# A change to a kernel

A Trainium2 kernel in raw Bass. Each change is traced through the code before it is run; then its result is given, and at the end why.

## The inputs

From the reference program:

~~~python
D_MODEL = 1024
BATCH = 1
SEQ = 512
DEPTH = 1
GRID_W = 64
NA_HEADS = 8
NA_HEAD_DIM = 64
NA_WIDTH = NA_HEADS * NA_HEAD_DIM
NA_WIN_ROWS = 8
NA_WIN_COLS = 16
DIFF_HEADS = 4
DIFF_HEAD_DIM = 64
DIFF_V_DIM = 2 * DIFF_HEAD_DIM
DIFF_QK = DIFF_HEADS * 2 * DIFF_HEAD_DIM
DIFF_WIDTH = DIFF_HEADS * DIFF_V_DIM
MIX_WIDTH = NA_WIDTH + DIFF_WIDTH
IN_WIDTH = 3 * NA_WIDTH + 2 * DIFF_QK + DIFF_WIDTH
IN_SPLITS = (NA_WIDTH, 2 * NA_WIDTH, 3 * NA_WIDTH, 3 * NA_WIDTH + DIFF_QK, 3 * NA_WIDTH + 2 * DIFF_QK)
ATTN_BLOCK = 128
T5_BUCKETS = 32
T5_MAX_DIST = 128
PEER_HEADS = 8
PEER_NKEYS = 128
PEER_N = PEER_NKEYS * PEER_NKEYS
PEER_DKEY = 256
PEER_TOPK = 16
PEER_CHUNK = 128
LN_EPS = 1e-5
DN_ALPHA = (2.0 * DEPTH) ** 0.25
DN_BETA = (8.0 * DEPTH) ** -0.25
NEG_BIG = -1e30
kernel_name = "hybrid_natten_diffattn_peer_encoder"
_drawn_inputs = setup_inputs
def setup_inputs(seed: int = 0) -> dict:
    key = jax.random.key(seed)
    ks = jax.random.split(key, 24)
    nrm = jax.random.normal
    f32 = jnp.float32
    d = D_MODEL
    return {
        "x": nrm(ks[0], (BATCH, SEQ, d), f32),
        "c": nrm(ks[1], (BATCH, d), f32),
        "w_ada": nrm(ks[2], (DEPTH, d, 6 * d), f32) * (0.2 * d ** -0.5),
        "b_ada": nrm(ks[3], (DEPTH, 6 * d), f32) * 0.01,
        "w_in": nrm(ks[4], (DEPTH, d, IN_WIDTH), f32) * d ** -0.5,
        "w_out": nrm(ks[5], (DEPTH, MIX_WIDTH, d), f32) * (MIX_WIDTH ** -0.5 * DN_BETA),
        "na_rpb": nrm(ks[6], (DEPTH, NA_HEADS, 2 * NA_WIN_ROWS - 1, 2 * NA_WIN_COLS - 1), f32) * 0.1,
        "t5_bias": nrm(ks[7], (T5_BUCKETS, DIFF_HEADS), f32) * 0.1,
        "lambda_q1": nrm(ks[8], (DEPTH, DIFF_HEAD_DIM), f32) * 0.1,
        "lambda_k1": nrm(ks[9], (DEPTH, DIFF_HEAD_DIM), f32) * 0.1,
        "lambda_q2": nrm(ks[10], (DEPTH, DIFF_HEAD_DIM), f32) * 0.1,
        "lambda_k2": nrm(ks[11], (DEPTH, DIFF_HEAD_DIM), f32) * 0.1,
        "diff_subln": 1.0 + 0.02 * nrm(ks[12], (DEPTH, DIFF_V_DIM), f32),
        "ln1_g": 1.0 + 0.02 * nrm(ks[13], (DEPTH, d), f32),
        "ln1_b": 0.02 * nrm(ks[14], (DEPTH, d), f32),
        "w_query": nrm(ks[15], (DEPTH, d, PEER_HEADS * PEER_DKEY), f32) * d ** -0.5,
        "sub_keys": nrm(ks[16], (DEPTH, 2, PEER_NKEYS, PEER_DKEY // 2), f32) * (PEER_DKEY // 2) ** -0.5,
        "expert_down": nrm(ks[17], (DEPTH, PEER_N, d), f32) * d ** -0.5,
        "expert_up": nrm(ks[18], (DEPTH, PEER_N, d), f32) * DN_BETA,
        "ln2_g": 1.0 + 0.02 * nrm(ks[19], (DEPTH, d), f32),
        "ln2_b": 0.02 * nrm(ks[20], (DEPTH, d), f32),
    }
def setup_inputs(seed=0):
    import zlib
    import numpy as np
    out = dict(_drawn_inputs(seed))
    spreads = {}
    factors = {'na_rpb': 2.71,
     'lambda_k1': 4.971,
     'lambda_q2': 5.427,
     'diff_subln': 2.797,
     'ln2_g': 2.835,
     'ln2_b': 2.949}
    for name, (base, spread) in spreads.items():
        noise = np.random.default_rng([zlib.crc32(name.encode()), seed]).standard_normal(out[name].shape)
        drawn = base * np.exp(spread * noise) if base else spread * noise
        out[name] = __import__('jax').numpy.asarray(drawn.astype(out[name].dtype))
    for name, factor in factors.items():
        out[name] = (out[name] * factor).astype(out[name].dtype)
    return out
~~~

## The kernel

This version passes the check below. Parts that the changes do not touch are left out, as marked.

~~~python
import math
from contextlib import ExitStack
import numpy as np
import concourse.bass as bass
from concourse import mybir
F32 = mybir.dt.float32
U32 = mybir.dt.uint32
ALU = mybir.AluOpType
ACT = mybir.ActivationFunctionType
AX_X = mybir.AxisListType.X
P = 128
D = 1024
SEQ = 512
TILES = SEQ // P
KB = D // P
HALF = 512
GRID_W = 64
GRID_H = SEQ // GRID_W
NA_HEADS, DH = 8, 64
WIN_ROWS, WIN_COLS = 8, 16
RPB_R, RPB_C = 2 * WIN_ROWS - 1, 2 * WIN_COLS - 1
DIFF_HEADS = 4
# ... lines 23 to 28 left out
REMOVED = -3.4e38
T5_SPAN = SEQ + 3 * (P // 8)
T5_COPIES = P // GRID_H
COLS = P // GRID_H
OCTET = 8 * GRID_H
# ... lines 34 to 40 stand in the diff
ADA_CHUNKS, IN_CHUNKS = 12, 6
ADA_FIRST = 4
IN_ORDER = [2, 5, 3, 4, 0, 1]
ADA_ON_DVE = [KB, KB, 5, 5]
# ... lines 45 to 48 left out
HEAD_ORDER = [0, 1, 8, 2, 3, 9, 4, 5, 10, 6, 7, 11]
ATT = [(t, h) for t in range(TILES) for h in HEAD_ORDER]
# ... lines 51 to 54 left out
QUERY_SLOT = [1, 0, 1, 0]
# ... lines 56 to 58 left out
def maps_of(a):
    return 1 if ATT[a][1] < NA_HEADS else 2
NA_TABLE = [0, 1, 1, 0]
NA_LOAD = [0, 1, 1, 2]
def key_blocks(a):
    return WINDOW // P if ATT[a][1] < NA_HEADS else SEQ // P
# ... lines 65 to 67 left out
def phase_a_groups():
    g = [("cols", ()), ("rpb_cols", ())]
# ... lines 70 to 76 left out
    for a in range(len(ATT) + 3):
        if a < len(ATT):
            g += [("scores", (a, m)) for m in range(maps_of(a))]
        if 2 <= a < len(ATT) + 2:
            g += [("probs_t", (a - 2,))]
        if a >= 3:
            g += [("values", (a - 3,))]
# ... lines 84 to 92 left out
HEAD_AT = [(t, h) for pair in range(2) for half in range(2) for t in (2 * pair, 2 * pair + 1)
# ... lines 94 to 103 left out
def query_step(slot):
    for c, t, first in QUERY_AT:
        if first <= slot < first + 4 * KB:
            return c, t, (slot - first) // KB, (slot - first) % KB
    return None
def group_at(slot):
    if slot in KEYS_AT:
        return ("key_scores", KEYS_AT[slot])
    if slot in U_AT:
        return ("u_t", U_AT[slot])
    step = query_step(slot)
    return ("query", (step[0], step[2], step[1], 2)) if step and step[3] == KB - 1 else None
# ... lines 116 to 125 stand in the diff
def gather_order():
    order = []
    for at in range(SETS + UP_LAG):
        order += [("down", at)] if at < SETS else []
        order += [("up", at - UP_LAG)] if at >= UP_LAG else []
    return order
# ... lines 132 to 151 left out
FIRST_PROJ = INDEX[("proj", (STREAM.index(("proj", IN_ORDER[0])), IN_ORDER[0], 0))]
LAST_PROJ = INDEX[("proj", (STREAM.index(("proj", IN_ORDER[-1])), IN_ORDER[-1], 3))]
LAST_ADA = INDEX[("ada", (STREAM.index(("ada", ADA_CHUNKS - 1)), ADA_CHUNKS - 1, 0))]
EVAC = [evacuated(g) for g in range(len(GROUPS))]
EVACS_DVE = sum(on_dve for on_dve, _ in EVAC)
EVACS_ACT = len(EVAC) - EVACS_DVE
MAPS_BEFORE = [sum(maps_of(b) for b in range(a)) for a in range(len(ATT) + 1)]
DIFFS_BEFORE = [sum(maps_of(b) == 2 for b in range(a)) for a in range(len(ATT) + 1)]
def build(nc, x, c, w_ada, b_ada, w_in, w_out, na_rpb, t5_bias, lambda_q1, lambda_k1, lambda_q2,
# ... lines 161 to 163 left out
    with ctx:
        def sb(name, shape, dt=F32):
            return ctx.enter_context(nc.sbuf_tensor(name, shape, dt))
        def sem(name):
            return ctx.enter_context(nc.semaphore(name))
        x_sb = sb("x_sb", [P, TILES, D])
        region_q, region_w = 16 * HALF, WSLOTS * KB * HALF
        big = sb("big", [P, region_q + region_w + 2 * D + KB * SEQ + 4096])
        at = region_q + region_w
        ln_tmp = big[:, at:at + 2 * D].rearrange("p (a d) -> p a d", a=2)
        region_h = big[:, at + 2 * D:at + 2 * D + KB * SEQ]
        misc = big[:, at + 2 * D + KB * SEQ:at + 2 * D + KB * SEQ + 4096]
# ... lines 176 to 178 left out
        ident = sb("ident", [P, P])
# ... lines 180 to 182 left out
        small = sb("small", [P, 64])
        stats = sb("stats", [P, 2, 6])
        cols = sb("cols", [P, 3 * KB])
# ... lines 186 to 190 left out
        mixed = region_h[:, :].rearrange("p (t d) -> p t d", t=TILES)
        first_sum = region_h[:, 0:ADA_FIRST * HALF].rearrange("p (i n) -> p i n", i=ADA_FIRST)
        pool_sum = region_h[:, ADA_FIRST * HALF:(ADA_FIRST + 2) * HALF].rearrange("p (i n) -> p i n", i=2)
        pool_tmp = region_h[:, (ADA_FIRST + 2) * HALF:(ADA_FIRST + 3) * HALF]
        ln2_rows = mods[:, 1:3, :]
        qk_t = region_qw[:, 0:16 * HALF].rearrange("p (b s) -> p b s", s=HALF)
        na_stage = region_qw[:, 0:2 * NA_ROW].rearrange("p (g n) -> p g n", g=2)
        t5_place_sb = region_qw[0:T5_BUCKETS, 4096:4096 + D]
        rpb_t = region_qw[0:T5_BUCKETS, 5120:5120 + NA_HEADS * RPB_R]
# ... lines 200 to 207 left out
        w_flat = [big[:, region_q + i * KB * HALF:region_q + (i + 1) * KB * HALF] for i in range(WSLOTS)]
        w_slot = [w.rearrange("p (k n) -> p k n", k=KB) for w in w_flat]
        t5_bias_sb = w_flat[T5_SLOT][:, 0:DIFF_HEADS * T5_SPAN].rearrange("p (h j) -> p h j", h=DIFF_HEADS)
        v_beside = w_flat[T5_SLOT][:, 3072:4096].rearrange("p (i d) -> p i d", i=2)
        places = [region_v[:, i, :] for i in range(4)]
        for slot in (T5_SLOT,) + tuple(OUT_SLOT):
            places += [w_flat[slot][:, i * D:(i + 1) * D] for i in range(4)]
        na_place_sb = mods[0:T5_BUCKETS, 0:2, :].rearrange("p t (e m) -> p (t e) m", m=2 * P)
        na_bias = w_flat[NA_SLOT].rearrange("p (i o h s) -> p i o h s", i=2, h=NA_HEADS, o=4)
        v_sb = region_v
        u_sb = region_h[:, :].rearrange("p (t d) -> p t d", t=TILES)
        x_norm = region_v
        ada_sum = misc[:, 0:1024].rearrange("p (r n) -> p r n", r=2)
        ones = misc[:, 3072:3200]
        t5_line = misc[0:DIFF_HEADS * T5_COPIES, 1024:2048]
# ... lines 223 to 228 stand in the diff
        match = misc[:, 3072:3584].rearrange("p (a k e) -> p a k e", a=2, k=TOPK)
        cand = misc[:, 3072:3328]
        top_v = misc[:, 3584:3616].rearrange("p (a k) -> p a k", a=2)
        top_i = misc[:, 3616:3648].bitcast(U32).rearrange("p (a k) -> p a k", a=2)
# ... lines 233 to 238 left out
        gate_exps = misc[:, 3808:3840].rearrange("p (r k) -> p r k", r=2)
        acts = misc[:, 3840:3872].rearrange("p (r k) -> p r k", r=2)
        weights = misc[:, 3872:3904].rearrange("p (r k) -> p r k", r=2)
        gate_sum = misc[:, 3904:3906]
# ... lines 243 to 249 stand in the diff
        var4 = small[:, 36:40]
        rstd4 = small[:, 40:44]
        neg_half = small[:, 44:48]
# ... lines 253 to 265 stand in the diff
        mod_ps = pair[3][:, 0:2 * KB]
        spare_bank = pair[3][:, HALF:D]
        na_scr = nc.dram_tensor("na_scr", [GRID_W * 4 * NA_ROW], F32, kind="Internal")
        t5_scr = nc.dram_tensor("t5_scr", [DIFF_HEADS * T5_COPIES * D], F32, kind="Internal")
# ... lines 270 to 283 left out
        pe_group = sem("pe_group")
        act_evac = sem("act_evac")
        dve_evac = sem("dve_evac")
# ... lines 287 to 300 left out
        dve_step = sem("dve_step")
        pool_step = sem("pool_step")
        var_ready = sem("var_ready")
        rstd_ready = sem("rstd_ready")
        exp_done = sem("exp_done")
# ... lines 306 to 312 stand in the diff
        ln_var = sem("ln_var")
        ln_dev = sem("ln_dev")
        u_copied = sem("u_copied")
        dot_done = sem("dot_done")
# ... lines 317 to 319 left out
        diag_done = sem("diag_done")
        up_done = sem("up_done")
        sums_read = sem("sums_read")
        var2_ready = sem("var2_ready")
# ... lines 324 to 330 stand in the diff
            sp.dma_start(rows_nat[0:KB, :], c.rearrange("a (k p) -> (a k) p", p=P)).then_inc(cols_in, 16)
            sp.dma_start(rows_nat[KB:3 * KB, :], b_ada[0, 0:2 * D].rearrange("(k p) -> k p", p=P)).then_inc(cols_in, 16)
            sp.dma_start(rpb_nat, na_rpb[0].rearrange("h r c -> (h r) c")).then_inc(rpb_in, 16)
            for r in range(GRID_H):
                sp.dma_start(x_sb[r::GRID_H, :, :], x[0, r * GRID_W:(r + 1) * GRID_W, :]
# ... lines 336 to 340 left out
            def chunk_used(n):
# ... lines 342 to 346 left out
                else:
                    sp.wait_ge(pe_group, INDEX[("proj", (n, i, 3))] + 1)
            def load_chunk(n):
                kind, i = STREAM[n]
                src = (w_ada if kind == "ada" else w_in)[0, :, i * HALF:(i + 1) * HALF]
# ... lines 352 to 360 left out
            sp.wait_ge(pe_group, INDEX[("na_table", (3,))] + 1)
# ... lines 362 to 369 left out
            def load_na_bias(i, t):
                for r in range(GRID_H):
                    sp.dma_start(na_bias[r::GRID_H, i, :, :, :].rearrange("p o h s -> p (o h) s"),
                                 bass.AP(na_scr, t * COLS * 4 * NA_ROW + (GRID_H - 1 - r) * 8,
                                         [[4 * NA_ROW, COLS], [RPB_R * 8, 4 * NA_HEADS], [1, OCTET]]))\
# ... lines 375 to 382 left out
            for r in range(GRID_H):
                sp.dma_start(t5_bias_sb[r::GRID_H, :, :],
                             bass.AP(t5_scr, (GRID_H - 1 - r) * GRID_W + COLS - 1,
                                     [[D - 1, COLS], [T5_COPIES * D, DIFF_HEADS], [1, T5_SPAN]])).then_inc(t5_bias_in, 16)
            chunk_used(last_chunk[QUERY_SLOT[0]])
            sp.dma_start(w_slot[QUERY_SLOT[0]], w_query[0, :, 0:HALF].rearrange("(k p) n -> p k n", p=P))\
              .then_inc(w_in_slot[QUERY_SLOT[0]], 16)
            for i, slot in reversed(list(enumerate(OUT_SLOT))):
                chunk_used(last_chunk[slot])
                sp.dma_start(w_slot[slot], w_out[0, :, i * HALF:(i + 1) * HALF]
                             .rearrange("(k p) n -> p k n", p=P)).then_inc(w_in_slot[slot], 16)
            sp.wait_ge(dve_evac, EVAC[INDEX[("scores", (ATT.index((0, NA_HEADS - 1)), 0))]][1])
            load_na_bias(0, 3)
            sp.wait_ge(dve_evac, EVAC[INDEX[("scores", (len(ATT) - 1, maps_of(len(ATT) - 1) - 1))]][1])
# ... lines 397 to 400 left out
            def load_query(c, last_use):
                sp.wait_ge(pe_group, INDEX[last_use] + 1)
# ... lines 403 to 413 left out
            for t in range(TILES):
                sp.wait_ge(y_ready, t + 1)
                for r in range(GRID_H):
                    sp.dma_start(out[0, r * GRID_W + t * COLS:r * GRID_W + (t + 1) * COLS, :],
                                 ln_tmp[r::GRID_H, 1, :]).then_inc(stored, 16)
            sp.wait_ge(stored, 16 * GRID_H * TILES)
        @block.gpsimd
        def _(pool):
            steps = [0]
            def link(ins):
                steps[0] += 1
                ins.then_inc(pool_step, 1)
                pool.wait_ge(pool_step, steps[0])
            nc.gpsimd.memset(rpb_t, 1.0).then_inc(ones_set, 1)
# ... lines 428 to 465 left out
            pool.wait_ge(dve_evac, EVAC[INDEX[("values", (last,))]][1])
            pool.wait_ge(pe_group, INDEX[("values", (last,))] + 1)
            for n, gather in enumerate(GATHERS):
# ... lines 469 to 472 left out
                if n == FIRST_SETS:
                    pool.wait_ge(pe_group, INDEX[("out", (TILES - 1, 1))] + 1)
# ... lines 475 to 479 left out
        def _(pe):
# ... lines 481 to 497 left out
            def wait_for_bank(g):
                before = before_in_bank(g)
                if before is not None and GROUPS[g] != ("h_dve", (6,)):
                    on_dve, count = EVAC[before]
                    pe.wait_ge(dve_evac if on_dve else act_evac, count)
            def query_weights(c, first, n):
                loads = {(0, 0): 1, (0, 1): 1, (1, 0): 1, (1, 1): 1, (2, 0): 2, (3, 0): 2, (0, 2): 3, (1, 2): 3,
                         (2, 2): 4, (3, 2): 4}[c, first]
                slot = QUERY_SLOT[c]
                pe.wait_ge(w_in_slot[slot], 16 * (STREAM_LOADS[slot] + loads))
                for t in range(first, first + n):
                    pe.wait_ge(act_evac, EVAC[INDEX[("u_t", (t, 1))]][1])
            def query_part(ps, c, b, first, n, k):
                lo = (first % 2) * P
                return nc.tensor.matmul(ps[:, 0:n * P], w_slot[QUERY_SLOT[c]][:, k, b * P:(b + 1) * P],
                                        u_t[:, k, lo:lo + n * P], start=(k == 0), stop=(k == KB - 1))
            def u_columns(ps, t, s):
                pe.wait_ge(u_ready, t + 1)
                for i in range(4):
                    k = 4 * s + i
                    last = nc.tensor.transpose(ps[:, i * P:(i + 1) * P], u_sb[:, t, k * P:(k + 1) * P], ident[:, :])
                return last
            def key_products(ps, c, t):
                lo = (t % 2) * P
                pe.wait_ge(act_evac, EVAC[INDEX[query_of(c, t)]][1])
                for i in range(4):
                    last = nc.tensor.matmul(ps[:, i * P:(i + 1) * P], query_t[:, i, lo:lo + P],
                                            keys_t[:, i % 2, :], start=True, stop=True)
                return last
            for g, (kind, args) in enumerate(FIRST_GROUPS):
                ps = bank_of(g)
                wait_for_bank(g)
                if kind == "cols":
                    pe.wait_ge(cols_in, 32)
                    last = nc.tensor.transpose(ps[:, 0:3 * KB], rows_nat, ident[0:3 * KB, 0:3 * KB])
                elif kind == "rpb_cols":
                    pe.wait_ge(rpb_in, 16)
                    last = nc.tensor.transpose(ps[0:RPB_C, 0:NA_HEADS * RPB_R], rpb_nat,
                                               ident[0:NA_HEADS * RPB_R, 0:NA_HEADS * RPB_R])
                elif kind == "na_table":
                    j, = args
                    if j == 0:
                        pe.wait_ge(place_in, 16)
                        pe.wait_ge(dve_evac, EVAC[INDEX[("rpb_cols", ())]][1])
                    half, heads = j // 2, slice((j % 2) * NA_ROW // 16, (j % 2 + 1) * NA_ROW // 16)
                    rows = ps[:, 0:NA_ROW // 2].rearrange("p (m e) -> p m e", e=8)
                    for e in range(8):
                        last = nc.tensor.matmul(rows[:, :, e], na_place_sb[:, e, half * P:(half + 1) * P],
                                                rpb_t[:, heads], start=True, stop=True)
                elif kind == "t5_line":
# ... lines 548 to 551 left out
                    last = product(ps[0:DIFF_HEADS * T5_COPIES, :], [(t5_rep[:, :], t5_place_sb[:, s * HALF:(s + 1) * HALF])])
                elif kind == "keys_t":
                    pe.wait_ge(keys_in, 16)
                    for a in range(2):
                        last = nc.tensor.transpose(ps[:, a * P:(a + 1) * P], keys_nat[:, a, :], ident[:, :])
                elif kind == "ada":
                    _, i, _ = args
                    pe.wait_ge(ada_summed, i + 1)
                    last = product(ps[:, :], [(ones, ada_sum[:, i % 2, :])])
                elif kind in ("h_act", "h_dve"):
                    k, = args
# ... lines 563 to 569 stand in the diff
                        pe.wait_ge(act_evac, EVAC[INDEX[("h_act", (KB - 1,))]][1])
                        pe.wait_ge(dve_evac, EVAC[INDEX[("h_dve", (KB - 2,))]][1])
                    if b == 0:
                        pe.wait_ge(w_in_slot[n % WSLOTS], 16 * (n // WSLOTS + 1))
                    w = w_slot[n % WSLOTS]
                    if which % 3 == 2:
# ... lines 576 to 578 left out
                elif kind == "scores":
                    a, m = args
                    t, h = ATT[a]
                    if h < NA_HEADS:
# ... lines 583 to 589 stand in the diff
                        last = product(ps[:, :], [(query, qk_t[part:part + DH, k_at, :])])
                    else:
                        for first, n, at in octet_runs(t):
                            last = nc.tensor.matmul(ps[:, at * OCTET:(at + n) * OCTET], query,
                                                    qk_t[part:part + DH, k_at, first * OCTET:(first + n) * OCTET],
                                                    start=True, stop=True)
                elif kind == "probs_t":
                    a, = args
                    if maps_of(a) == 1:
                        pe.wait_ge(exp_done, MAPS_BEFORE[a + 1])
                    else:
                        pe.wait_ge(diff_done, DIFFS_BEFORE[a + 1])
                    for k in range(key_blocks(a)):
                        last = nc.tensor.transpose(ps[:, k * P:(k + 1) * P],
                                                   probs[:, a % 3, 0, k * P:(k + 1) * P], ident[:, :])
                elif kind == "values":
                    a, = args
                    t, h = ATT[a]
                    pe.wait_ge(act_evac, EVAC[INDEX[("probs_t", (a,))]][1])
                    lo, n = (h * DH, DH) if h < NA_HEADS else (HALF + (h - NA_HEADS) * P, P)
                    if h >= NA_HEADS:
                        last = product(ps[:, 0:n], [(probs_t[:, a % 2, k, :], v_sb[:, k, lo:lo + n]) for k in range(4)])
                    elif t in (0, TILES - 1):
                        last = product(ps[:, 0:n], [(probs_t[:, a % 2, k, :], v_sb[:, NEAR[t][2 * k] // 2, lo:lo + n])
                                                    for k in range(2)])
                    else:
                        if (t, h) == (1, 0):
                            pe.wait_ge(beside_ready, 4)
                        last = product(ps[:, 0:n], [(probs_t[:, a % 2, 0, :], v_sb[:, t, lo:lo + n]),
                                                    (probs_t[:, a % 2, 1, :], v_beside[:, t - 1, lo:lo + n])])
                elif kind == "mix_t":
                    t, s = args
                    pe.wait_ge(mixed_ready, t + 1)
                    for i in range(4):
                        k = 4 * s + i
                        last = nc.tensor.transpose(ps[:, i * P:(i + 1) * P], mixed[:, t, k * P:(k + 1) * P], ident[:, :])
                elif kind == "out":
                    t, s = args
                    pe.wait_ge(act_evac, EVAC[INDEX[("mix_t", (t, 1))]][1])
# ... lines 629 to 646 left out
            firsts_act = sum(not EVAC[g][0] for g in range(len(FIRST_GROUPS)))
            pe.wait_ge(act_evac, firsts_act)
            pe.wait_ge(dve_evac, EVACS_DVE)
            for at in range(SETS):
# ... lines 651 to 663 left out
                if step:
# ... lines 665 to 670 left out
                    last = query_part(bank_of(g), c, b, first, 2, k)
                    if k == KB - 1:
                        last.then_inc(pe_group, 1)
                elif group_at(at):
                    kind, args = group_at(at)
                    g = INDEX[kind, args]
                    wait_for_bank(g)
                    last = u_columns(bank_of(g), *args) if kind == "u_t" else key_products(bank_of(g), *args)
                    last.then_inc(pe_group, 1)
        @block.scalar
        def _(act):
            act.wait_ge(dve_evac, EVAC[INDEX[("cols", ())]][1])
            nc.scalar.activation(c_exp, c_col, ACT.Exp, scale=-1.0).then_inc(c_exp_done, 1)
            def ln_deviation(n):
                act.wait_ge(ln_var, n + 1)
                nc.scalar.activation(ln_std[:, 0:1], mean_var[:, 1:2], ACT.Sqrt, bias=eps).then_inc(ln_dev, 1)
            def gate(head):
# ... lines 688 to 690 left out
                nc.scalar.activation(gate_exps[:, head % 2, :], at_head(gate_arg, head), ACT.Exp,
                                     accum_out=gate_sum[:, head % 2:head % 2 + 1]).then_inc(gate_done, 1)
# ... lines 693 to 695 left out
            def evacuate(g):
                kind, args = GROUPS[g]
                ps = bank_of(g)
                act.wait_ge(pe_group, g + 1)
                if kind == "u_t":
                    t, s = args
                    lo = (t % 2) * P
                    dst = u_t[:, 4 * s:4 * s + 4, lo:lo + P]
                    ps = ps.rearrange("p (k s) -> p k s", k=4)
                elif kind == "query":
                    c, b, first, n = args
                    lo = (first % 2) * P
                    dst = query_t[:, b, lo:lo + n * P]
                    ps = ps[:, 0:n * P]
                else:
                    c, t = args
                    dst = key_scores[:, t % 2, 2 * (c % 2):2 * (c % 2) + 2, :]
# ... lines 713 to 717 left out
                nc.scalar.activation(dst, ps, ACT.Copy).then_inc(act_evac, 1)
            for g, (kind, args) in enumerate(FIRST_GROUPS):
                ps = bank_of(g)
# ... lines 721 to 730 left out
                        gate(1)
                    evacuate(g)
                    continue
                if kind == "scores":
# ... lines 735 to 747 stand in the diff
                if g == FIRST_PROJ:
                    act.wait_ge(lam_sum, 2)
                    nc.scalar.activation(lam, lam, ACT.Exp).then_inc(lam_exp, 1)
                if kind == "na_table" and args[0] == 2:
                    act.wait_ge(shift_ready, 1)
                    for t in range(TILES):
                        nc.scalar.activation(x_norm[:, t, :], x_sb[:, t, :], ACT.Identity, bias=shift4[:, t:t + 1],
                                             scale=rstd4[:, t:t + 1]).then_inc(norm_ready, 1)
                act.wait_ge(pe_group, g + 1)
                if kind == "h_act":
                    k, = args
                    act.wait_ge(mod_ready, 1)
                    nc.scalar.activation(h_t[:, k, :], ps[:, :], ACT.Identity, bias=mod_cols[:, k:k + 1],
                                         scale=mod_cols[:, KB + k:KB + k + 1]).then_inc(act_evac, 1)
                    continue
                scale = 1.0
# ... lines 764 to 773 stand in the diff
                    dst = keys_t[:, :, :].rearrange("p a n -> p (a n)")
                elif kind == "proj":
                    _, which, b = args
                    if (which, b) == (0, 0):
                        act.wait_ge(na_written, 16)
                    if which % 3 == 2:
# ... lines 780 to 790 stand in the diff
                    dst = probs_t[:, a % 2, 0:key_blocks(a), :].rearrange("p k s -> p (k s)")
                elif kind == "mix_t":
                    t, s = args
                    dst = mix_t[:, t % 2, 4 * s:4 * s + 4, :].rearrange("p k s -> p (k s)")
                nc.scalar.activation(dst, ps, ACT.Copy, scale=scale).then_inc(act_evac, 1)
                if (kind, args) == ("na_table", (3,)):
                    act.wait_ge(act_evac, EVAC[g][1])
                    nc.scalar.dma_start(bass.AP(na_scr, 0, [[NA_ROW, P], [P * NA_ROW, 2], [1, NA_ROW]]), na_stage)\
                      .then_inc(na_written, 16)
                if kind == "proj" and args[1:] == (4, 3):
                    for t in (1, 2):
                        nc.scalar.activation(v_beside[0:OCTET, t - 1, :], v_sb[0:OCTET, t + 1, 0:HALF], ACT.Copy)\
                          .then_inc(beside_ready, 1)
                        nc.scalar.activation(v_beside[OCTET:P, t - 1, :], v_sb[OCTET:P, t - 1, 0:HALF], ACT.Copy)\
                          .then_inc(beside_ready, 1)
                if (kind, args) == ("t5_line", (1,)):
                    act.wait_ge(act_evac, EVAC[g][1])
                    nc.scalar.dma_start(bass.AP(t5_scr, 0, [[D, DIFF_HEADS * T5_COPIES], [1, D]]), t5_line)\
                      .then_inc(t5_written, 16)
            def diagonals(head):
                act.wait_ge(weight_done, head + 1)
                for j in range(TOPK):
# ... lines 813 to 815 left out
                    nc.scalar.activation(diag[:, j, :], ident[:, :], ACT.Copy,
                                         scale=weights[:, head % 2, j:j + 1]).then_inc(diag_done, 1)
                    if at >= EVAC_AFTER and group_at(at - EVAC_AFTER):
                        evacuate(INDEX[group_at(at - EVAC_AFTER)])
            def deviation(t):
                act.wait_ge(var2_ready, t + 1)
                nc.scalar.activation(rstd4[:, 0:1], mean_var[:, 1:2], ACT.Sqrt, bias=eps).then_inc(sqrt_done, 1)
            act.wait_ge(pe_group, INDEX[("out", (TILES - 1, 1))] + 1)
# ... lines 824 to 836 left out
        def _(dve):
# ... lines 838 to 840 left out
            def link(ins):
                steps[0] += 1
                ins.then_inc(dve_step, 1)
                dve.wait_ge(dve_step, steps[0])
            def statistics(src):
                for s in range(2):
                    last = v.bn_stats(stats[:, s, :], src[:, s * HALF:(s + 1) * HALF])
                link(last)
            def ln_step(t, step):
# ... lines 850 to 854 left out
                elif step in (2, 6):
                    dve.wait_ge(ln_dev, 2 * t + 1 + step // 6)
                    link(v.reciprocal(ln_std[:, 1:2], ln_std[:, 0:1]))
                    dst = x1 if step == 2 else tmp
                    link(v.tensor_scalar(dst, x1, mean_var[:, 0:1], ln_std[:, 1:2], ALU.subtract, ALU.mult))
                    link(v.tensor_tensor(dst, dst, ln1_rows[:, 0, :] if step == 2 else mods[:, 2, :], ALU.mult))
                elif step == 3:
                    link(v.tensor_tensor(x1, x1, ln1_rows[:, 1, :], ALU.add))
                elif step == 7:
                    v.tensor_tensor(u_sb[:, t, :], tmp, mods[:, 1, :], ALU.add).then_inc(u_ready, 1)
            def add_mix(t):
                for s in range(2):
                    g = INDEX[("out", (t, s))]
                    if (t, s) == (0, 0):
                        dve.wait_ge(dve_evac, EVAC[LAST_ADA][1])
                        dve.wait_ge(ln1_in, 32)
                    y = ln_tmp[:, 1, s * HALF:(s + 1) * HALF]
                    xs = x_sb[:, t, s * HALF:(s + 1) * HALF]
                    dve.wait_ge(pe_group, g + 1)
                    v.tensor_tensor(y, bank_of(g), mods[:, 0, s * HALF:(s + 1) * HALF], ALU.mult).then_inc(dve_evac, 1)
                    dve.wait_ge(dve_evac, EVAC[g][1])
                    link(v.scalar_tensor_tensor(out=xs, in0=xs, scalar=ALPHA, in1=y, op0=ALU.mult, op1=ALU.add))
# ... lines 877 to 879 left out
            def scale_heads(t):
                rsqrt_var(DIFF_HEADS)
                o4 = mixed[:, t, HALF:D].rearrange("p (h e) -> p h e", h=DIFF_HEADS)
                for i in range(DIFF_HEADS):
                    last = v.tensor_scalar(o4[:, i, :], o4[:, i, :], rstd4[:, i:i + 1], 1.0 - LAMBDA_INIT,
                                           ALU.mult, ALU.mult)
                link(last)
                v.tensor_tensor(o4, o4, subln[:, :].unsqueeze(1).to_broadcast([P, DIFF_HEADS, P]),
                                ALU.mult).then_inc(mixed_ready, 1)
            v.memset(ones, 1.0)
# ... lines 890 to 900 stand in the diff
            dve.wait_ge(x_in, 16 * GRID_H)
            for t in range(TILES):
                for s in range(2):
                    last = v.bn_stats(stats[:, s, :], x_sb[:, t, s * HALF:(s + 1) * HALF])
# ... lines 905 to 910 left out
            v.tensor_tensor(c_exp, c_exp, c_col, ALU.mult).then_inc(c_ready, 1)
            dve.wait_ge(c_ready, 1)
            rsqrt_var(TILES)
            v.scalar_tensor_tensor(out=shift4[:, :], in0=mean_var4[:, :, 0], scalar=-1.0, in1=rstd4,
                                   op0=ALU.mult, op1=ALU.mult).then_inc(shift_ready, 1)
            def sum_chunk(n):
                at = STREAM.index(("ada", n))
                dve.wait_ge(w_in_slot[at % WSLOTS], 16 * (at // WSLOTS + 1))
                if n >= ADA_FIRST + 2:
                    dve.wait_ge(dve_evac, EVAC[INDEX[("ada", (STREAM.index(("ada", n - 2)), n - 2, 0))]][1])
# ... lines 921 to 923 left out
                link(v.tensor_scalar(acc, w[:, 0, :], c_exp[:, 0:1], None, ALU.mult))
                for k in range(1, ks):
                    last = v.scalar_tensor_tensor(out=acc, in0=w[:, k, :], scalar=c_exp[:, k:k + 1], in1=acc,
                                                  op0=ALU.mult, op1=ALU.add)
# ... lines 928 to 933 left out
            v.tensor_tensor(mod_cols[:, 0:KB], mod_ps[:, 0:KB], cols[:, KB:2 * KB], ALU.add)
            v.scalar_tensor_tensor(out=mod_cols[:, KB:2 * KB], in0=mod_ps[:, KB:2 * KB], scalar=1.0,
                                   in1=cols[:, 2 * KB:3 * KB], op0=ALU.add, op1=ALU.add).then_inc(mod_ready, 1)
            dve.wait_ge(mod_ready, 1)
            for g, (kind, args) in enumerate(GROUPS):
                ps = bank_of(g)
                if kind == "ada":
# ... lines 941 to 947 left out
                    dst = mods[:, part - 2, s * HALF:(s + 1) * HALF]
                    v.scalar_tensor_tensor(out=dst, in0=ps[:, :], scalar=0.0 if part == 3 else 1.0, in1=dst,
                                           op0=ALU.add, op1=ALU.add).then_inc(dve_evac, 1)
                elif kind == "h_dve":
                    k, = args
                    dve.wait_ge(pe_group, g + 1)
                    v.tensor_scalar(h_t[:, k, :], ps[:, :], mod_cols[:, KB + k:KB + k + 1], mod_cols[:, k:k + 1],
                                    ALU.mult, ALU.add).then_inc(dve_evac, 1)
                    if k == KB - 2:
                        dve.wait_ge(rows_in, 80)
                        for i in range(2):
                            v.tensor_tensor_reduce(out=lam_in[:, 2 * i, :], in0=lam_in[:, 2 * i, :],
                                                   in1=lam_in[:, 2 * i + 1, :], scale=1.0, scalar=0.0, op0=ALU.mult,
                                                   op1=ALU.add, accum_out=lam[:, i:i + 1]).then_inc(lam_sum, 1)
                        dve.wait_ge(lam_exp, 1)
                        link(v.tensor_tensor(neg_lambda, lam[:, 1:2], lam[:, 0:1], ALU.subtract))
                        link(v.tensor_scalar_add(neg_lambda, neg_lambda, -LAMBDA_INIT))
                        sum_chunk(ADA_FIRST)
                elif kind == "scores":
# ... lines 967 to 996 stand in the diff
                    dve.wait_ge(pe_group, g + 1)
                    if h < NA_HEADS:
                        slot = (a % 3) * 2
                        v.tensor_scalar(mixed[:, t, h * DH:(h + 1) * DH], ps[:, 0:DH], row_inv[:, slot:slot + 1],
# ... lines 1001 to 1007 stand in the diff
                        sq = ln_tmp[:, 0, 0:HALF]
                        link(v.tensor_tensor(sq, o, o, ALU.mult))
                        link(v.tensor_reduce(var4, sq.rearrange("p (h e) -> p h e", h=DIFF_HEADS), AX_X, ALU.add))
                        v.tensor_scalar_mul(var4, var4, 1.0 / P).then_inc(var_ready, 1)
                    if a == len(ATT) - 1:
                        scale_heads(t)
# ... lines 1014 to 1022 stand in the diff
                lo = 0 if step < 3 else 8
                top, where = top_v[:, :, lo:lo + 8], top_i[:, :, lo:lo + 8]
                if step == 0 and head % 2 == 0:
                    dve.wait_ge(act_evac, EVAC[INDEX[("key_scores", (h // 2, t))]][1])
# ... lines 1027 to 1035 left out
                elif step == 5:
                    link(v.tensor_tensor(cand.rearrange("p (i j) -> p i j", i=TOPK),
                                         top_v[:, 0, :].unsqueeze(2).to_broadcast([P, TOPK, TOPK]),
                                         top_v[:, 1, :].unsqueeze(1).to_broadcast([P, TOPK, TOPK]), ALU.add))
# ... lines 1040 to 1060 left out
                elif step == 14:
                    link(v.tensor_tensor(match, match, top_if.unsqueeze(2).to_broadcast([P, 2, TOPK, TOPK]), ALU.mult))
                elif step == 15:
                    link(v.tensor_reduce(found, match, AX_X, ALU.add))
                    link(v.tensor_tensor(at_head(gate_arg, head), best_v, best_v[:, 0:1].to_broadcast([P, TOPK]),
                                         ALU.subtract))
                    v.scalar_tensor_tensor(out=at_head(expert_idx, head), in0=found[:, 0, :], scalar=float(NKEYS),
                                           in1=found[:, 1, :], op0=ALU.mult, op1=ALU.add).then_inc(idx_ready, 1)
            def weigh(head):
# ... lines 1070 to 1075 left out
                v.scalar_tensor_tensor(out=weights[:, k, :], in0=gate_exps[:, k, :], scalar=gate_sum[:, k:k + 1],
                                       in1=acts[:, k, :], op0=ALU.mult, op1=ALU.mult).then_inc(weight_done, 1)
            def residual(t):
# ... lines 1079 to 1081 left out
                for s in range(2):
                    half = slice(s * HALF, (s + 1) * HALF)
                    v.tensor_tensor(sums[:, half], pair[t % 2][:, half], mods[:, 3, half], ALU.mult)\
                     .then_inc(sums_read, 1)
                dve.wait_ge(sums_read, 2 * (t + 1))
                link(v.scalar_tensor_tensor(out=sums, in0=x_sb[:, t, :], scalar=ALPHA, in1=sums,
                                            op0=ALU.mult, op1=ALU.add))
                for s in range(2):
                    last = v.bn_stats(stats[:, s, :], sums[:, s * HALF:(s + 1) * HALF])
                link(last)
                v.bn_aggr(mean_var, stats[:, :, :]).then_inc(var2_ready, 1)
            def finish(t):
                dve.wait_ge(sqrt_done, t + 1)
                link(v.reciprocal(rstd4[:, 1:2], rstd4[:, 0:1]))
                link(v.tensor_scalar(sums, sums, mean_var[:, 0:1], rstd4[:, 1:2], ALU.subtract, ALU.mult))
                link(v.tensor_tensor(sums, sums, ln2_rows[:, 0, :], ALU.mult))
                if t > 0:
                    dve.wait_ge(stored, 16 * GRID_H * t)
                v.tensor_tensor(ln_tmp[:, 1, :], sums, ln2_rows[:, 1, :], ALU.add).then_inc(y_ready, 1)
# ... lines 1101 to 1110 left out
            for head in range(HEADS):
# ... lines 1112 to 1117 left out
                for j in range(TOPK):
# ... lines 1119 to 1121 left out
                    v.tensor_tensor_reduce(out=places[place], in0=places[place], in1=u_cur[:, :], scale=1.0,
                                           scalar=0.0, op0=ALU.mult, op1=ALU.add,
                                           accum_out=dots[:, at:at + 1]).then_inc(dot_done, 1)
# ... lines 1125 to 1135 left out
                        dve.wait_ge(ln2_in, 32)
                    residual(RESIDUAL_AFTER[head])
                if head - 1 in RESIDUAL_AFTER:
                    finish(RESIDUAL_AFTER[head - 1])
# ... lines 1140 to 1155 stand in the diff
    valid = (col[None] >= start[:, None]) & (col[None] < start[:, None] + WIN_COLS)
    off = np.clip(col[None] - col[:, None], -(WIN_COLS - 1), WIN_COLS - 1) + WIN_COLS - 1
    place = np.zeros((T5_BUCKETS, GRID_W, GRID_W), np.float32)
    for o in range(RPB_C):
        place[o] = (off == o) & valid
    place[RPB_C] = np.where(valid, 0.0, NEG_BIG)
# ... lines 1162 to 1164 left out
def t5_placement():
    rel = np.arange(D) - (SEQ - 1)
# ... lines 1167 to 1177 left out
def kernel(**inputs):
# ... lines 1179 to 1184 left out
    arrays, args = {}, []
    for name, a in given.items():
        arrays[f"in_{name}"] = a
        args.append(nc.dram_tensor(f"in_{name}", a.shape, mybir.dt.from_np(a.dtype), kind="ExternalInput").ap())
    args.append(nc.dram_tensor("out_x", (1, SEQ, D), F32, kind="ExternalOutput").ap())
# ... lines 1190 to 1192 left out
~~~

## The check

Each version is built for the chip and then run in the instruction-level simulator with its race detector on. The run must end, and the outputs must be finite and agree with the reference within bounds. A version can fail by a data race, a semaphore race, a deadlock, NaN or inf, wrong values, a read of memory that it has not written, or a refusal by the build. The simulator fills memory that was never written with NaN and refuses most reads of bytes that still belong to an earlier tile.

## Change 1, to the kernel above

~~~diff
--- before.py
+++ after.py
@@ -34,7 +34,7 @@
 NEAR = [[0, 1, 2, 3], [2, 3, 4, 1], [4, 5, 6, 3], [4, 5, 6, 7]]
 WINDOW = 4 * OCTET
 NA_ROW = NA_HEADS * RPB_R * 8
-BANKS = 6
+BANKS, ATT_BANKS = 6, 8
 WSLOTS = 5
 HEADS = TILES * PEER_HEADS
 SETS = HEADS * TOPK
@@ -116,10 +116,14 @@
 GROUPS = FIRST_GROUPS + [group_at(i) for i in range(SETS) if group_at(i)]
 INDEX = {g: i for i, g in enumerate(GROUPS)}
 ON_DVE = ("cols", "rpb_cols", "h_dve", "ada", "scores", "values", "out")
+FIRST_ATTENTION = INDEX[("scores", (0, 0))]
+LAST_ATTENTION = INDEX[("values", (len(ATT) - 1,))]
 def query_of(c, t):
     return next(("query", (c, 3, first, n)) for first, n in ((t, 1), (t - t % 2, 2))
                 if ("query", (c, 3, first, n)) in INDEX)
 def bank_at(g):
+    if FIRST_ATTENTION <= g <= LAST_ATTENTION:
+        return (g - FIRST_ATTENTION) % ATT_BANKS
     return g % BANKS if g < len(FIRST_GROUPS) else 4 + g % 2
 def before_in_bank(g):
     return next((i for i in range(g - 1, -1, -1) if bank_at(i) == bank_at(g)), None)
@@ -223,6 +227,7 @@
         rpb_nat = misc[0:NA_HEADS * RPB_R, 2048:2048 + RPB_C]
         rows_nat = misc[0:3 * KB, 2080:2080 + P]
         probs = misc[:, 0:3072].rearrange("p (r m s) -> p r m s", r=3, m=2)
+        diff_raw = [probs[:, i, 1, :] for i in range(2)]
         probs_t = misc[:, 3072:4096].rearrange("p (r k s) -> p r k s", r=2, k=4)
         key_scores = misc[:, 0:2048].rearrange("p (t h n) -> p t h n", t=2, h=4)
         query_t = misc[:, 2048:3072].rearrange("p (b s) -> p b s", b=4)
@@ -243,7 +248,7 @@
         iota16 = sb("iota16", [P, TOPK])
         c_col = cols[:, 0:KB]
         c_exp = small[:, 8:16]
-        max_neg = small[:, 16:22]
+        ratio = small[:, 16:22]
         row_sum = small[:, 22:28]
         row_inv = small[:, 28:34]
         mean_var = small[:, 34:36]
@@ -253,13 +258,13 @@
         neg_lambda = small[:, 48:49]
         lam = small[:, 49:51]
         inv_o = small[:, 51:52]
-        row_max = small[:, 52:58]
+        row_min = small[:, 52:58]
         ln_std = small[:, 58:60]
         eps = small[:, 60:61]
         sums = ln_tmp[:, 0, :]
         lam_in = ln_tmp[:, 0, 0:4 * DH].rearrange("p (a d) -> p a d", a=4)
         pair = [ctx.enter_context(nc.psum_tensor(f"pair{i}", [P, D], F32)) for i in range(4)]
-        bank = [pair[i // 2][:, (i % 2) * HALF:(i % 2 + 1) * HALF] for i in range(BANKS)]
+        bank = [pair[i // 2][:, (i % 2) * HALF:(i % 2 + 1) * HALF] for i in range(ATT_BANKS)]
         u_cur = pair[3]
         def bank_of(g):
             return spare_bank if GROUPS[g] == ("h_dve", (6,)) else bank[bank_at(g)]
@@ -306,7 +311,6 @@
         diff_done = sem("diff_done")
         mixed_ready = sem("mixed_ready")
         u_ready = sem("u_ready")
-        max_ready = sem("max_ready")
         ada_summed = sem("ada_summed")
         idx_ready = sem("idx_ready")
         place_in_use = [sem(f"place_in_use{i}") for i in range(PLACES)]
@@ -324,7 +328,6 @@
         sqrt_done = sem("sqrt_done")
         y_ready = sem("y_ready")
         stored = sem("stored")
-        first_attention = INDEX[("scores", (0, 0))]
         block = ctx.enter_context(nc.Block())
         @block.sync
         def _(sp):
@@ -563,7 +566,8 @@
                     if k == 0:
                         pe.wait_ge(norm_ready, TILES)
                     for t in range(TILES):
-                        last = nc.tensor.transpose(ps[:, t * P:(t + 1) * P], x_norm[:, t, k * P:(k + 1) * P], ident[:, :])
+                        by_row = ps[:, t * P:(t + 1) * P].rearrange("p (o r e) -> p o e r", o=2, r=GRID_H)
+                        last = nc.tensor.transpose(by_row, x_norm[:, t, k * P:(k + 1) * P], ident[:, :])
                 elif kind == "proj":
                     n, which, b = args
                     if g == FIRST_PROJ:
@@ -583,7 +587,7 @@
                         part, q_at, k_at = (h % 2) * DH, h // 2, 4 + h // 2
                     else:
                         part, q_at, k_at = m * DH, 8 + h - NA_HEADS, 12 + h - NA_HEADS
-                    if g == first_attention:
+                    if g == FIRST_ATTENTION:
                         pe.wait_ge(act_evac, EVAC[LAST_PROJ][1])
                     query = qk_t[part:part + DH, q_at, t * P:(t + 1) * P]
                     if h >= NA_HEADS:
@@ -735,13 +739,13 @@
                     a, m = args
                     h = ATT[a][1]
                     slot = (a % 3) * 2 + m
-                    act.wait_ge(max_ready, MAPS_BEFORE[a] + m + 1)
-                    raw, exps = probs[:, a % 3, m, :], probs[:, a % 3, m, :]
                     if h < NA_HEADS:
-                        raw = probs[:, a % 3, 1, 0:WINDOW].rearrange("p (o r e) -> p o r e", o=4, r=GRID_H)
-                        exps = probs[:, a % 3, 0, 0:WINDOW].rearrange("p (o e r) -> p o r e", o=4, r=GRID_H)
-                    nc.scalar.activation(exps, raw, ACT.Exp,
-                                         bias=max_neg[:, slot:slot + 1],
+                        raw = exps = probs[:, a % 3, 0, 0:WINDOW]
+                    else:
+                        raw = diff_raw[m].rearrange("p (r o e) -> p o r e", r=GRID_H, e=8)
+                        exps = probs[:, a % 3, m, :].rearrange("p (o r e) -> p o r e", r=GRID_H, e=8)
+                    act.wait_ge(dve_evac, EVAC[g][1])
+                    nc.scalar.activation(exps, raw, ACT.Exp, bias=row_min[:, slot:slot + 1], scale=-1.0,
                                          accum_out=row_sum[:, slot:slot + 1]).then_inc(exp_done, 1)
                 if kind in ON_DVE:
                     continue
@@ -764,10 +768,12 @@
                 if kind == "na_table":
                     j, = args
                     ps = ps[:, 0:NA_ROW // 2]
+                    scale = -1.0
                     dst = na_stage[:, j // 2, (j % 2) * NA_ROW // 2:(j % 2 + 1) * NA_ROW // 2]
                 elif kind == "t5_line":
                     s, = args
                     ps = ps[0:DIFF_HEADS * T5_COPIES, :]
+                    scale = -1.0
                     dst = t5_line[:, s * HALF:(s + 1) * HALF]
                 elif kind == "keys_t":
                     ps = ps[:, 0:2 * NKEYS]
@@ -780,11 +786,12 @@
                         dst = v_sb[:, b, (which // 3) * HALF:(which // 3 + 1) * HALF]
                     else:
                         dst = qk_t[:, (which // 3) * 8 + (which % 3) * 4 + b, :]
-                        if which == 1:
-                            dst = dst.rearrange("p (o r e) -> p o e r", o=8, r=GRID_H)
-                            ps = ps.rearrange("p (o e r) -> p o e r", o=8, r=GRID_H)
+                        if which in (0, 3, 4):
+                            order = "p (o e r) -> p o r e" if which != 4 else "p (r o e) -> p o r e"
+                            dst = dst.rearrange(order, e=8, r=GRID_H)
+                            ps = ps.rearrange("p (o r e) -> p o r e", e=8, r=GRID_H)
                         if which % 3 == 0:
-                            scale = DH ** -0.5
+                            scale = -DH ** -0.5
                 elif kind == "probs_t":
                     a, = args
                     ps = ps[:, 0:key_blocks(a) * P]
@@ -890,11 +897,11 @@
             v.memset(eps, LN_EPS)
             g = INDEX[("cols", ())]
             dve.wait_ge(pe_group, g + 1)
-            v.tensor_copy(cols[:, :], bank[g % BANKS][:, 0:3 * KB]).then_inc(dve_evac, 1)
+            v.tensor_copy(cols[:, :], bank_of(g)[:, 0:3 * KB]).then_inc(dve_evac, 1)
             g = INDEX[("rpb_cols", ())]
             dve.wait_ge(ones_set, 1)
             dve.wait_ge(pe_group, g + 1)
-            v.tensor_copy(rpb_t[0:RPB_C, :], bank[g % BANKS][0:RPB_C, 0:NA_HEADS * RPB_R]).then_inc(dve_evac, 1)
+            v.tensor_copy(rpb_t[0:RPB_C, :], bank_of(g)[0:RPB_C, 0:NA_HEADS * RPB_R]).then_inc(dve_evac, 1)
             dve.wait_ge(t5_in, 32)
             v.tensor_copy(t5_rep[:, :].rearrange("p (h r) -> p h r", h=DIFF_HEADS),
                           t5_lhs.unsqueeze(2).to_broadcast([T5_BUCKETS, DIFF_HEADS, T5_COPIES])).then_inc(t5_ready, 1)
@@ -967,30 +974,25 @@
                     a, m = args
                     t, h = ATT[a]
                     slot = (a % 3) * 2 + m
-                    if g == first_attention:
+                    if g == FIRST_ATTENTION:
                         dve.wait_ge(t5_written, 16)
                     if h == 0 and t != 2:
                         dve.wait_ge(na_bias_in[NA_LOAD[t]], 16 * GRID_H)
                     if (t, h) == (0, NA_HEADS):
                         dve.wait_ge(t5_bias_in, 16 * GRID_H)
                     keys = key_blocks(a) * P
-                    scored = ps[:, 0:keys]
                     if h < NA_HEADS:
                         bias = na_bias[:, NA_TABLE[t], :, h, :]
-                        scored = scored.rearrange("p (o s) -> p o s", o=4)
-                        dst = probs[:, a % 3, 1, 0:keys].rearrange("p (o s) -> p o s", o=4)
+                        scored = ps[:, 0:keys].rearrange("p (o s) -> p o s", o=4)
+                        dst = probs[:, a % 3, 0, 0:keys].rearrange("p (o s) -> p o s", o=4)
                     else:
                         lo = (TILES - 1 - t) * COLS
-                        bias = t5_bias_sb[:, h - NA_HEADS, lo:lo + SEQ].rearrange("p (r e) -> p e r", r=GRID_H)
-                        scored = scored.rearrange("p (e r) -> p e r", r=GRID_H)
-                        dst = probs[:, a % 3, m, :].rearrange("p (e r) -> p e r", r=GRID_H)
+                        bias = t5_bias_sb[:, h - NA_HEADS, lo:lo + SEQ]
+                        scored, dst = ps[:, :], diff_raw[m]
                     dve.wait_ge(pe_group, g + 1)
                     v.tensor_tensor_reduce(out=dst, in0=scored, in1=bias, scale=1.0,
-                                           scalar=-3.0e38, op0=ALU.add, op1=ALU.max,
-                                           accum_out=row_max[:, slot:slot + 1]).then_inc(dve_evac, 1)
-                    dve.wait_ge(dve_evac, EVAC[g][1])
-                    v.tensor_scalar_mul(max_neg[:, slot:slot + 1], row_max[:, slot:slot + 1], -1.0)\
-                     .then_inc(max_ready, 1)
+                                           scalar=3.0e38, op0=ALU.add, op1=ALU.min,
+                                           accum_out=row_min[:, slot:slot + 1]).then_inc(dve_evac, 1)
                 elif kind == "values":
                     a, = args
                     t, h = ATT[a]
@@ -1001,7 +1003,9 @@
                                         None, ALU.mult).then_inc(dve_evac, 1)
                     else:
                         lo = HALF + (h - NA_HEADS) * P
-                        v.tensor_copy(mixed[:, t, lo:lo + P], ps[:, 0:P]).then_inc(dve_evac, 1)
+                        slot = (a % 3) * 2
+                        v.tensor_scalar(mixed[:, t, lo:lo + P], ps[:, 0:P], row_inv[:, slot:slot + 1],
+                                        None, ALU.mult).then_inc(dve_evac, 1)
                     if h == NA_HEADS + DIFF_HEADS - 1:
                         dve.wait_ge(dve_evac, EVAC[g][1])
                         o = mixed[:, t, HALF:D]
@@ -1014,9 +1018,9 @@
                     elif h == HEAD_ORDER[0] and t > 0:
                         scale_heads(t - 1)
                 if kind == "scores" and args[1] == maps_of(args[0]) - 1 and args[0] >= 1:
-                    finish_maps(v, dve, link, args[0] - 1, row_inv, row_sum, exp_done, neg_lambda, probs, diff_done)
+                    finish_maps(v, dve, link, dve_evac, args[0] - 1, row_inv, row_sum, exp_done, neg_lambda, ratio, probs, diff_done)
                 if kind == "probs_t" and args[0] == len(ATT) - 2:
-                    finish_maps(v, dve, link, len(ATT) - 1, row_inv, row_sum, exp_done, neg_lambda, probs, diff_done)
+                    finish_maps(v, dve, link, dve_evac, len(ATT) - 1, row_inv, row_sum, exp_done, neg_lambda, ratio, probs, diff_done)
             def choose(head, step):
                 t, h = HEAD_AT[head]
                 h0, h1 = key_scores[:, t % 2, h % 4, 0:NKEYS], key_scores[:, t % 2, h % 4, NKEYS:2 * NKEYS]
@@ -1140,16 +1144,18 @@
             weigh(HEADS - 1)
             residual(TILES - 1)
             finish(TILES - 1)
-def finish_maps(v, dve, link, a, row_inv, row_sum, exp_done, neg_lambda, probs, diff_done):
+def finish_maps(v, dve, link, dve_evac, a, row_inv, row_sum, exp_done, neg_lambda, ratio, probs, diff_done):
     lo = (a % 3) * 2
     n = maps_of(a)
+    if a >= 3:
+        dve.wait_ge(dve_evac, EVAC[INDEX[("values", (a - 3,))]][1])
     dve.wait_ge(exp_done, MAPS_BEFORE[a + 1])
     link(v.reciprocal(row_inv[:, lo:lo + n], row_sum[:, lo:lo + n]))
     if n == 2:
-        link(v.tensor_tensor(row_inv[:, lo + 1:lo + 2], row_inv[:, lo + 1:lo + 2], neg_lambda, ALU.mult))
-        link(v.tensor_scalar(probs[:, a % 3, 1, :], probs[:, a % 3, 1, :], row_inv[:, lo + 1:lo + 2], None, ALU.mult))
-        v.scalar_tensor_tensor(out=probs[:, a % 3, 0, :], in0=probs[:, a % 3, 0, :], scalar=row_inv[:, lo:lo + 1],
-                               in1=probs[:, a % 3, 1, :], op0=ALU.mult, op1=ALU.add).then_inc(diff_done, 1)
+        link(v.scalar_tensor_tensor(out=ratio[:, lo:lo + 1], in0=row_inv[:, lo + 1:lo + 2], scalar=neg_lambda,
+                                    in1=row_sum[:, lo:lo + 1], op0=ALU.mult, op1=ALU.mult))
+        v.scalar_tensor_tensor(out=probs[:, a % 3, 0, :], in0=probs[:, a % 3, 1, :], scalar=ratio[:, lo:lo + 1],
+                               in1=probs[:, a % 3, 0, :], op0=ALU.mult, op1=ALU.add).then_inc(diff_done, 1)
 def na_placement():
     col = np.arange(GRID_W)
     start = np.clip(col - WIN_COLS // 2, 0, GRID_W - WIN_COLS)
~~~

### Trace

1. The hunks in diff order:
 - `BANKS, ATT_BANKS = 6, 8`, with `bank_at` using `(g - FIRST_ATTENTION) % ATT_BANKS`: attention groups rotate over all eight PSUM banks, both halves of `pair[3]` included.
 - `diff_raw`: a view of `probs[:, 0, 1]` and `probs[:, 1, 1]`, i.e. `misc` columns 512:1024 and 1536:2048.
 - `small`: `max_neg` becomes `ratio` (16:22) and `row_max` becomes `row_min` (52:58).
 - `max_ready` goes; `first_attention` becomes a module constant.
 - `by_row`: the transposes for `h_t` write a permuted column order into PSUM.
 - ACT `scores`: exp runs in place for NA and from `diff_raw` for diff, with `scale=-1.0`, waiting on `dve_evac`.
 - `na_table`, `t5_line` and the query projections are evacuated negated; the reorders on `which` change.
 - `bank[g % BANKS]` becomes `bank_of(g)` for two early copies.
 - DVE `scores`: a min reduction, no negation step.
 - Diff `values` are scaled by `row_inv`; `finish_maps` forms `ratio` and takes `dve_evac`.

2. Banks 6 and 7 on entry. `before_in_bank` finds nothing earlier with `bank_at` 6 or 7, so the first attention group in each has no bank wait. Is the old content still being read? `mod_ps` is `pair[3][:, 0:16]`, read by DVE before `mod_ready`. `spare_bank` holds `("h_dve", (6,))`. On PE, the first `proj` executes `pe.wait_ge(dve_evac, EVAC[INDEX[("h_dve", (KB - 2,))]][1])`. KB-2 is 6, and that evacuation follows both `mod_ps` reads on DVE (with `dve.wait_ge(mod_ready, 1)` between). Attention comes later on PE, after `pe.wait_ge(act_evac, EVAC[LAST_PROJ][1])`. Closed.

3. Banks inside and after attention. The printed loop emits only scores, probs_t and values, so the index range is contiguous. Group FIRST+8 reuses bank 0 and waits for FIRST's evacuation. A later group in `g % BANKS` searches backwards through `bank_at`, so it finds the attention user of the same bank. Banks 6 and 7 next serve `u_cur`, whose writer is not printed. Its data is `u_sb`, produced after `u_ready`, behind the `out` groups, which lie behind `mix_t`, `mixed_ready` and all the `values` evacuations on DVE. Each `values` matmul waited for its `probs_t` evacuation on ACT. Every use of `pair[3]` in attention is ordered ahead of it.

4. Did the six-bank rotation protect something else? `probs_t` SBUF slot a%2: ACT writes slot for a after `pe_group` passes probs_t(a), issued in iteration a+2. `values(a-2)` ran in iteration a+1. The TensorE page of the Trainium skill says matmuls complete in program order, so `pe_group` at that count covers it. No bank wait was needed.

5. Column order from `by_row`. `x_sb[r::GRID_H]` puts row r, column c at partition 8c+r. A transpose emits columns in order (o, e, r) with c=8o+e. The view `"p (o r e) -> p o e r"` has steps 64, 1, 8, so token (o,r,e) lands at 64o+8r+e inside its 128 columns. First: j=0 goes to 0; j=1 (r=1) goes to 8; j=8 (e=1) goes to 1; j=127 goes to 127. All 128 positions are covered. The elements are fp32, so the pair rule for 1- or 2-byte transposes in the skill's PSUM page does not bite. The partition dim stays dim 0 and there are three free dims. Whether the builder's transpose compares 2-D shapes is not shown; the element count matches.

6. Projections, with `ps` now in (o r e) order for all 512 tokens. `which` 1 (NA keys) is stored directly as (o r e), the order the old code produced by rearranging. `which` 0 and 3 write through `"p (o e r) -> p o r e"`, so query column is 64o+8e+r = 8c+r, matching the partition order of `x_sb`. `which` 4 uses `"p (r o e) -> p o r e"`: raster order 64r+8o+e. V blocks take 128 `h_t` columns per block (matmul lines left out), so V rows are in (o r e).

7. Do probabilities match V? NA scores are (o r e) already and the exp is in place, so keys are (o r e). Diff scores are raster; the exp reads `"p (r o e) -> p o r e"` and writes `"p (o r e) -> p o r e"`. Both match V. `v_beside` copies halves of 64 partitions, which are still whole octets. The diff bias was read as `"p (r e) -> p e r"`, i.e. stored raster; it is now used straight against raster scores. Agreed.

8. Does the permuting diff exp overlap its own source? With m=1 and a%3==1, source and destination would be the same buffer. `HEAD_ORDER` has diff heads at positions 2, 5, 8, 11, and its length is 12, so every diff a has a%3==2. Destinations are `probs[:, 2, 0/1]`; sources are slots 0 and 1, m=1, which NA no longer uses. Disjoint.

9. Signs. Query scale is `-DH ** -0.5` for both kinds; both bias tables are negated, the mask becoming +1e30. DVE stores n = -s and `row_min` = -max(s), with seed 3.0e38 above the mask. ACT computes exp(-n + row_min) = exp(s - max). Masked entries give exp(about -1e30) = 0. No infinity.

10. Reuse of `probs[:, a%3, 0]`, now written by DVE earlier than before. For a=3, the last reader is probs_t(0) in iteration 2, before scores(3) on PE; `dve.wait_ge(pe_group, g + 1)` covers it. exp(0) was waited in `finish_maps` for a=0, after scores(1). For `diff_raw`, scores(5) follows finish_maps(2), which waited `exp_done` for both maps of 2. The first trips: a=0 writes `misc` 0:256, the old `ada_sum`; `pe_group` covers every earlier PE read of it. a=1 writes 1024:1280, where `t5_line` stood; `dve.wait_ge(t5_written, 16)` precedes it. Closed.

11. The removed `max_ready` wait. ACT now has `act.wait_ge(dve_evac, EVAC[g][1])` on the increment of the very instruction that writes both raw scores and `row_min`. `row_min` is overwritten at a+3, after DVE waited for exp(a). Closed.

12. `finish_maps`. For a=3 it waits for values(0), processed on DVE in iteration 3; the call occurs after scores(4). For a=47 it is called at probs_t(46), in iteration 48; values(44) was in iteration 47. The wait is always on an earlier DVE instruction, so no cycle. It also orders the new `row_inv` reads before the reciprocal overwrites them. `ratio` = inv1·neg_lambda·sum0 is linked, then E0 + ratio·E1; scaling by inv0 at `values` gives E0/s0 + neg_lambda·E1/s1, as before. `row_sum` is rewritten by exp(a+3) only after the scores(a+3) evacuation, behind the linked read.

13. Deadlock: DVE at scores(a+1) then waits exp(a); ACT issues exp(a) after scores(a) alone. For a diff a, PE probs_t(a) waits for `diff_done` after that. At the end, probs_t(47) waits for finish_maps(47), which DVE reaches at probs_t(46) without needing PE beyond scores(47). No cycle.

14. Weighing: the riskiest new accesses are banks 6 and 7, closed by the `h_dve` 6 wait on PE, and the shared `diff_raw`, closed by a%3==2 with the `exp_done` wait. The residual doubt is the builder's acceptance of the multi-dimensional transpose output. No fault was found; the forecast is a pass.

Verdict before the run: it passes the check (chance of passing: 87 in 100).

### Result

The version passed the check. It also gave the right result on a Trainium2 chip.

## Why change 1 passed

A near version failed with a data race:

~~~text
RaceCondition: Single-core race (core 0)
WRITE(small) without proper synchronization with prior op READ(small) which is DVE instruction #149, but this WRITE is only synchronized with DVE instructions through #147.
Prior Instruction I-10032 : DVE TensorScalarPtr wait:S[pe_group]>=57 out=[dt.float32@big_set+30720:[[38912, 128], [1, 64]]] in=[dt.float32@pair3_set+512:[[1024, 128], [1, 64]], dt.float32@small_set+28:[[64, 128], [1, 1]]] op0=AluOpType.mult reverse0=False op1=AluOpType.bypass reverse1=False apply_transpose=False is_tensor_scalar_addr=False is_scalar_tensor_tensor=False is_tensor_tensor_scan=False negate_second_output=False  update:S[dve_evac]++1
[cut]
~~~

From that version to this one:

~~~diff
--- before.py
+++ after.py
@@ -1019,7 +1019,7 @@
                         scale_heads(t - 1)
                 if kind == "scores" and args[1] == maps_of(args[0]) - 1 and args[0] >= 1:
-                    finish_maps(v, dve, link, args[0] - 1, row_inv, row_sum, exp_done, neg_lambda, ratio, probs, diff_done)
+                    finish_maps(v, dve, link, dve_evac, args[0] - 1, row_inv, row_sum, exp_done, neg_lambda, ratio, probs, diff_done)
                 if kind == "probs_t" and args[0] == len(ATT) - 2:
-                    finish_maps(v, dve, link, len(ATT) - 1, row_inv, row_sum, exp_done, neg_lambda, ratio, probs, diff_done)
+                    finish_maps(v, dve, link, dve_evac, len(ATT) - 1, row_inv, row_sum, exp_done, neg_lambda, ratio, probs, diff_done)
             def choose(head, step):
                 t, h = HEAD_AT[head]
@@ -1145,7 +1145,9 @@
             residual(TILES - 1)
             finish(TILES - 1)
-def finish_maps(v, dve, link, a, row_inv, row_sum, exp_done, neg_lambda, ratio, probs, diff_done):
+def finish_maps(v, dve, link, dve_evac, a, row_inv, row_sum, exp_done, neg_lambda, ratio, probs, diff_done):
     lo = (a % 3) * 2
     n = maps_of(a)
+    if a >= 3:
+        dve.wait_ge(dve_evac, EVAC[INDEX[("values", (a - 3,))]][1])
     dve.wait_ge(exp_done, MAPS_BEFORE[a + 1])
     link(v.reciprocal(row_inv[:, lo:lo + n], row_sum[:, lo:lo + n]))
~~~

The easiest place to break is `row_inv`, whose columns repeat every three attention steps. In the kernel before the change, DVE waited `dve.wait_ge(dve_evac, EVAC[g][1])` after every score reduction. That self-wait also covered the earlier `values` reads on DVE. The change removes it with the negation.

In this version `finish_maps` restores the order for a >= 3 with `dve.wait_ge(dve_evac, EVAC[INDEX[("values", (a - 3,))]][1])`, before `link(v.reciprocal(row_inv[:, lo:lo + n], ...))`.

The near version lacks that line. Its message names the prior read, I-10032: it reads `small` column 28, which is `row_inv` column 0, and `pair3_set+512`, bank 7. It writes 64 columns at `big` offset 30720, the start of `mixed`. That is `values` of a = 0. The writing instruction is cut from the message; likely it is the reciprocal of `finish_maps` for a = 3, which runs after scores(4). The message says that write is ordered only behind DVE instruction #147, while the read is #149.

The rule comes from the message: DVE queue order alone does not order a write behind an earlier DVE read. Whether a chip would be harmed is not shown.

The trace in hindsight. The forecast was right. Step 12 decided it: it found the wait on values(a-3) and what it orders. It credits "the new `row_inv` reads", yet the near version's race is on the older NA read, which the wait covers too.

Step 13 is false: "without needing PE beyond scores(47)". In iteration 47 the order is scores(47), probs_t(45), values(44). DVE handles values(44), and `finish_maps` for a = 47 waits for it, so PE must pass values(44). PE issues probs_t(45) and values(44) before probs_t(47), so there is still no cycle.

Step 11 lists the lost `max_ready` but omits the removed self-wait on `dve_evac`. Step 3 words one order backwards: `u_sb` is not produced after `u_ready`, since the write of `u_sb` is what raises `u_ready`. Its conclusion does not change, because that write still lies behind the `out` groups.

Step 6's V order and step 3's `u_cur` writer rested on left-out lines. The result settles these and step 14's doubt over the permuted transpose output.

To carry over. When an edit deletes an engine's wait on its own semaphore, list every earlier access on that engine that the wait also covered. For each small buffer reused in rotation, find the wait that now orders the old read before the next write.
